# A change to a kernel

A Trainium2 kernel in raw Bass. Each change is traced through the code before it is run; then its result is given, and at the end why.

## The inputs

From the reference program:

~~~python
D_MODEL = 1024
BATCH = 1
SEQ = 256
DEPTH = 2
CHUNK = 64
GDN_HEADS = 4
GDN_DK = 128
GDN_DV = 128
CONV_K = 4
GDN_QK = GDN_HEADS * GDN_DK
GDN_V = GDN_HEADS * GDN_DV
CONV_CH = 2 * GDN_QK + GDN_V
SWA_Q_HEADS = 8
SWA_KV_HEADS = 2
SWA_HEAD_DIM = 64
SWA_Q = SWA_Q_HEADS * SWA_HEAD_DIM
SWA_KV = SWA_KV_HEADS * SWA_HEAD_DIM
WINDOW = 128
WINDOW_CHUNKS = WINDOW // CHUNK
ROT_DIM = SWA_HEAD_DIM // 4
ROPE_THETA = 500000.0
D_FF = 3584
N_EXPERTS = 8
TOP_K = 2
EPS = 1e-6
IN_SPLITS = (GDN_QK, GDN_QK, GDN_V, GDN_V, GDN_HEADS, GDN_HEADS,
             SWA_Q, SWA_KV, SWA_KV, D_MODEL, D_MODEL)
IN_WIDTH = sum(IN_SPLITS)
kernel_name = "hybrid_gdn_swa_moe_block"
~~~

The reference program's inputs, by name, type and shape:

~~~text
x: float32 [1, 256, 1024]
c: float32 [1, 1024]
positions: int32 [1, 256]
ada_w: float32 [2, 1024, 6144]
ada_b: float32 [2, 6144]
norm_mix_w: float32 [2, 1024]
norm_ffn_w: float32 [2, 1024]
w_in: float32 [2, 1024, 4872]
conv_w: float32 [2, 4, 1536]
a_log: float32 [2, 4]
dt_bias: float32 [2, 4]
gdn_norm_w: float32 [2, 128]
sinks: float32 [2, 8]
w_a_out: float32 [2, 512, 1024]
w_b_out: float32 [2, 512, 1024]
w_mix_out: float32 [2, 1024, 1024]
ffn_w_gate: float32 [1, 1024, 3584]
ffn_w_up: float32 [1, 1024, 3584]
ffn_w_down: float32 [1, 3584, 1024]
router_w: float32 [1, 1024, 8]
router_b: float32 [1, 8]
moe_w_gate: float32 [1, 8, 1024, 3584]
moe_w_up: float32 [1, 8, 1024, 3584]
moe_w_down: float32 [1, 8, 3584, 1024]
final_norm_w: float32 [1024]
~~~

## The kernel

This version passes the check below. Parts that the changes do not touch are left out, as marked.

~~~python
import math
from contextlib import ExitStack
import numpy as np
import concourse.bass as bass
from concourse import mybir
F32 = mybir.dt.float32
F32R = mybir.dt.float32r
BF16 = mybir.dt.bfloat16
I32 = mybir.dt.int32
ALU = mybir.AluOpType
ACT = mybir.ActivationFunctionType
AX = mybir.AxisListType
P = 128
# ... lines 14 to 17 left out
def build_program(nc, x, c, positions, ada_w, ada_b, norm_mix_w, norm_ffn_w, w_in, conv_w, a_log,
# ... lines 19 to 22 left out
    L = ada_w.shape[0]
    KO = D // P
# ... lines 25 to 32 left out
    F = ffn_w_gate.shape[2]
    E = moe_w_gate.shape[1]
    FC = F // 512
# ... lines 36 to 43 left out
    RAWW = T + PAD
# ... lines 45 to 61 stand in the diff
            units.append((("wb", l, cc), True))
        for cc in range(2):
# ... lines 64 to 78 stand in the diff
    split_keys = [k for k, pe_ in units if pe_]
# ... lines 80 to 86 stand in the diff
        moe_units += [("g", fc, 0), ("g", fc, 1), ("u", fc, 0), ("u", fc, 1)]
        if fc > 0:
            moe_units += [("d", fc - 1, 0), ("d", fc - 1, 1)]
    moe_units += [("d", FC - 1, 0), ("d", FC - 1, 1)]
    mp = {k: n for n, k in enumerate(moe_units)}
# ... lines 92 to 95 left out
    def unit_dram(key):
        kind, l = key[0], key[1]
        if kind == "ada":
            q, kh = key[2:]
# ... lines 100 to 110 left out
        if kind == "mix":
            cc, kh = key[2:]
# ... lines 113 to 119 left out
    with ctx:
        def sb(name, shape, dt=F32, where=ctx):
            return where.enter_context(nc.sbuf_tensor(name, shape, dt))
        def sem(name):
# ... lines 124 to 131 stand in the diff
        ident = sb("ident", [P, P])
        ones = sb("ones", [P, P])
# ... lines 134 to 137 left out
        am0 = sb("am0", [P, P], BF16)
# ... lines 139 to 144 stand in the diff
        one_c = sb("one_c", [P, 1])
# ... lines 146 to 167 left out
        def wk(at, *shape):
            n = int(np.prod(shape))
            v = work[:, at:at + n]
            if len(shape) == 2:
                return v.rearrange("p (a b) -> p a b", a=shape[0])
            if len(shape) == 3:
                return v.rearrange("p (a b c) -> p a b c", a=shape[0], b=shape[1])
# ... lines 175 to 181 stand in the diff
        rw_raw = wk(14784, KO * E)
# ... lines 183 to 217 left out
        y_tmp = wk(11008, 4, T)
# ... lines 219 to 224 stand in the diff
        f_hi = [sb(f"f_hi{i}", [P, 2, T], F32R, gf) for i in range(2)]
# ... lines 226 to 238 stand in the diff
        e_xf = sb("e_xf", [P, KO, P], F32, ge)
        xg_hi = sb("xg_hi", [P, KO, P], F32R, ge)
        xg_lo = sb("xg_lo", [P, KO, P], F32R, ge)
        e_g = [sb(f"e_g{i}", [P, 512], F32, ge) for i in range(2)]
        e_h = [sb(f"e_h{i}", [P, 512], F32, ge) for i in range(2)]
        h_hi = [sb(f"h_hi{i}", [P, 4, P], F32R, ge) for i in range(2)]
        h_lo = [sb(f"h_lo{i}", [P, 4, P], F32R, ge) for i in range(2)]
        e_y = sb("e_y", [P, D], F32, ge)
        e_p = sb("e_p", [P, TB, P], F32, ge)
# ... lines 248 to 254 stand in the diff
        lg = sb("lg", [P, 12, TB, E], F32, ge)
        rsm = sb("rsm", [P, 24, E], F32, ge)
        slot_of = sb("slot_of", [P, TB, E + 4], F32, ge)
        wt_of = sb("wt_of", [P, TB, E + 4], F32, ge)
        cur = sb("cur", [P, 4, TB], F32, ge)
        metaf = sb("metaf", [P, 4], F32, ge)
        ge.close()
        landed = [sem(f"landed{i}") for i in range(RING)]
        taken = sem("taken")
# ... lines 264 to 276 left out
        small_hi = sem("small_hi")
# ... lines 278 to 283 stand in the diff
        rstd_s = sem("rstd_ready")
# ... lines 285 to 340 left out
        gate_s = sem("gates_ready")
# ... lines 342 to 344 left out
        xf_s = sem("channel_mixer_added")
# ... lines 346 to 355 left out
        fs_s = sem("ffn_silu")
        fh_s = sem("ffn_hidden")
# ... lines 358 to 369 left out
        xg_s = sem("xg_ready")
# ... lines 371 to 385 left out
        landed_at, level = [], [0] * RING
        for u, (key, _) in enumerate(units):
# ... lines 388 to 390 left out
        COL_AB, COL_C, COL_GN = P, P + L * 48, P + L * 48 + KO
# ... lines 392 to 402 left out
        def _(sp):
# ... lines 404 to 417 left out
            def load(u):
                key = units[u][0]
# ... lines 420 to 453 left out
            def expert_loads(item, e):
                for n, (kind, fc, half) in enumerate(moe_units):
                    sp.wait_ge(taken, U0 + n - RING + 1 + item * MU)
# ... lines 457 to 469 left out
            n_items = sp.value_load(meta[0:1, 0:1], min_val=E, max_val=E + 3)
# ... lines 471 to 479 left out
        def _(pool):
            n_chain = [0]
            def link(ins):
                n_chain[0] += 1
                ins.then_inc(pool_c, 1)
                pool.wait_ge(pool_c, n_chain[0])
            def keep(view, pattern, base, mult, op=ALU.is_ge, fill=0.0):
                link(pool.affine_select(out=view, in_=view, compare_op=op, fill=fill, base=base,
                                        pattern=pattern, channel_multiplier=mult))
# ... lines 489 to 494 stand in the diff
                               pattern=[[-1, P]], channel_multiplier=1).then_inc(consts, 1)
# ... lines 496 to 499 left out
            pool.tensor_copy(one_c[:], ones[:, 0:1]).then_inc(consts, 1)
# ... lines 501 to 506 left out
            for lev in range(7):
# ... lines 508 to 513 left out
                first = w if lev < 6 else 0
# ... lines 515 to 525 left out
            for l in range(L):
# ... lines 527 to 535 left out
                pool.tensor_tensor(x2, pr[2], pr[3], ALU.add).then_inc(rot_s, 1)
# ... lines 537 to 544 left out
        def _(act):
            n_chain = [0]
            def link(ins):
                n_chain[0] += 1
                ins.then_inc(act_c, 1)
                act.wait_ge(act_c, n_chain[0])
            done = [0]
            def hi(n, u_wait, ring_slot, buf, free):
                act.wait_ge(landed[ring_slot], u_wait)
                if free is not None:
                    act.wait_ge(split_used, free)
                act.copy(w_hi[buf][:], ring[:, ring_slot, :]).then_inc(hi_ready, 1)
            def ahead(key, by=1):
                upto = min(s_of[key] + by, S0 - 1)
# ... lines 559 to 569 stand in the diff
                                   ACT.Square, accum_out=stat[:, tb:tb + 1]).then_inc(ssq, 1)
# ... lines 571 to 573 left out
            def h_high(m, tmp):
                for kp in range(4):
                    act.wait_ge(hmod, 4 * m + kp + 1)
                    act.copy(hT_hi[:, 2 * kp:2 * kp + 2, :], tmp[:, 2 * kp:2 * kp + 2, :]).then_inc(h_hi_s, 1)
            act.wait_ge(cols_s, 1)
            act.activation(c_silu[:], cols[:, COL_C:COL_C + KO], ACT.Silu).then_inc(csil, 1)
            act.wait_ge(rope_pre, 1)
            act.activation(rope[:].rearrange("p t k e -> p (t k e)"), ang[:, 5, :], ACT.Sin).then_inc(rope_s, 1)
            act.copy(ba_hi[:].rearrange("p l k n -> p (l k n)"), ba_raw).then_inc(small_hi, 1)
            act.copy(rw_hi[:].rearrange("p k n -> p (k n)"), rw_raw).then_inc(small_hi, 1)
            for l in range(L):
                if l == 0:
# ... lines 586 to 593 stand in the diff
                    act.activation(qkv[:, 2 * j:2 * j + 2, :], cv[j % 2], ACT.Silu).then_inc(qkv_s, 1)
# ... lines 595 to 600 left out
                for j in range(6):
# ... lines 602 to 604 left out
                    act.copy(raw[j % 2][:, :, PAD:], ps[j % 2][:].rearrange("p (a b) -> p a b", a=2)).then_inc(raw_s, 1)
# ... lines 606 to 608 left out
                for j in (6, 7):
                    product(("qkvz", l, j))
                    act.activation(qkv[:, 2 * j:2 * j + 2, :].rearrange("p a b -> p (a b)"), ps[j % 2][:],
                                   ACT.Silu).then_inc(qkv_s, 1)
                product(("swq", l, 1))
                for tb in range(TB):
                    act.copy(a_qk[:, tb, 0:NQH, :].rearrange("p (j g) d -> p g j d", g=G),
                             ps[2 + tb][:].rearrange("p (g j d) -> p g j d", g=G, j=J)).then_inc(sw_s, 1)
                product(("swkv", l))
                for tb in range(TB):
                    act.copy(a_qk[:, tb, NQH:NQH + G, :],
                             ps[tb][:, 0:P].rearrange("p (g d) -> p g d", g=G)).then_inc(sw_s, 1)
                    act.copy(a_v[:, tb, :], ps[tb][:, P:2 * P]).then_inc(sw_s, 1)
# ... lines 622 to 640 left out
                act.copy(a_kT, ps[2][:, 0:T]).then_inc(att_a, 1)
# ... lines 642 to 671 left out
                                   ACT.Exp).then_inc(exps_s, 1)
# ... lines 673 to 679 stand in the diff
                    act.copy(dst.rearrange("p h d -> p (h d)"), ps[2 + n][:]).then_inc(tok_s, 1)
                for j in range(5):
                    gate(j)
                for n in range(NCH):
                    rows = slice((n % 2) * CHUNK, (n % 2 + 1) * CHUNK)
                    if n < 3:
                        ahead(("gate", l, 5 + n), 0)
                    act.wait_ge(vn_ps, NCH * l + n + 1)
                    act.copy(v_new[rows].rearrange("p h d -> p (h d)"), ps[5][rows, :]).then_inc(vn_s, 1)
                    act.wait_ge(o_ps, NCH * l + n + 1)
                    act.copy(OT[:, :, n * CHUNK:(n + 1) * CHUNK],
# ... lines 691 to 696 stand in the diff
# ... lines 697 to 703 left out
                act.copy(oa_hi[:], OT).then_inc(oa_h, 1)
                for cc in range(2):
                    ahead(("wb", l, cc), 1)
                    act.wait_ge(yb_s, 4 * l + 3 + cc)
                    act.copy(hT_hi[:, 4 * cc:4 * cc + 4, :], y_sum[:, 4 * cc:4 * cc + 4, :]).then_inc(y_hi_s, 1)
                ahead(("mix", l, 1, 1), 1)
                act.wait_ge(mix_s, 4 * (l + 1))
                if l == 0:
                    ahead(("fg", 0), 1)
# ... lines 713 to 733 stand in the diff
# ... lines 734 to 737 left out
            act.copy(xg_hi[:], e_xf[:]).then_inc(xgh_s, 1)
            act.copy(stat[:, 9:10], one_c[:]).then_inc(ms_s, 1)
            act.wait_ge(route_s, 1)
            n_items = act.value_load(meta[0:1, 0:1], min_val=E, max_val=E + 3)
            def copy_y(i):
                act.wait_ge(cb_ps, 4 * i + 1)
                act.wait_ge(split_used, S0 + MU * i)
                for n in range(2):
                    act.copy(e_y[:, n * 512:(n + 1) * 512], ps[6 + n][:]).then_inc(y_c, 1)
            with act.Fori(0, n_items) as i:
                def split(p):
                    act.wait_ge(landed[p % RING],
                                16 * (MU // RING) * i + (level[p % RING] + 16 * (p // RING + 1)))
                    act.wait_ge(split_used, MU * i + (S0 + p - NS_MOE + 1))
                    act.copy(w_hi[p % NS_MOE][:], ring[:, p % RING, :]).then_inc(hi_ready, 1)
# ... lines 753 to 755 left out
                for p, (kind, fc, half) in enumerate(moe_units):
                    if p + 2 < MU:
                        split(p + 2)
                    if kind == "g" and half == 1:
                        act.wait_ge(split_used, MU * i + (S0 + p + 1))
                        act.wait_ge(mh_s, FC * i + max(fc, 1))
                        act.activation(e_g[fc % 2][:], ps[2 * (fc % 2)][:], ACT.Silu).then_inc(ms_s, 1)
                    f = turned_after.get(p)
                    if f is not None:
                        act.wait_ge(mt_ps, FC * i + (f + 2))
                        act.wait_ge(split_used, MU * i + (S0 + (mp[("d", f - 2, 1)] + 1 if f >= 2 else 0)))
                        act.copy(h_hi[f % 2][:].rearrange("p a b -> p (a b)"), ps[4][:]).then_inc(mhh_s, 1)
                    if (kind, fc, half) == ("d", FC - 2, 1):
                        act.wait_ge(ga_s, 2 * i + 4)
                        act.wait_ge(split_used, MU * i + (S0 + mp[("u", FC - 1, 1)] + 1))
                        act.copy(xg_hi[:], e_xf[:]).then_inc(xgh_s, 1)
            copy_y(n_items)
            act.wait_ge(xf_s, 2)
            norm(4, e_tmp)
        @block.tensor
        def _(pe):
# ... lines 777 to 780 left out
            def by_channel(o, wh, wl, xh, xl, start, stop):
                pe.matmul(o, wh, xh, start=start, stop=False)
                pe.matmul(o, wh, xl, start=False, stop=False)
# ... lines 784 to 792 stand in the diff
# ... lines 793 to 799 left out
            def two_blocks(key, bank):
                wh, wl = parts(key, KO)
                for t in range(2):
                    for ko in range(KO):
                        ins = by_channel(ps[bank][:, t * T:(t + 1) * T], wh[:, ko, t * P:(t + 1) * P],
                                         wl[:, ko, t * P:(t + 1) * P], hT_hi[:, ko, :], hT_lo[:, ko, :],
                                         ko == 0, ko == KO - 1)
                ins.then_inc(split_used, 1)
            def gate_row(n, dg, banks):
                pe.wait_ge(gtd_s, n)
                for k in range(2):
                    ins = pe.matmul(ps[banks[k]][:], ones[:],
                                    dg[:, 4 * k:4 * k + 4, :].rearrange("p a b -> p (a b)"), start=True, stop=True)
                ins.then_inc(gt_ps, 1)
            pe.wait_ge(consts, 1)
            pe.wait_ge(setup_in, SETUP_IN)
# ... lines 816 to 833 stand in the diff
# ... lines 834 to 838 left out
# ... lines 839 to 845 stand in the diff
                    two_blocks(("qkvz", l, j), j % 2)
# ... lines 847 to 950 left out
                for n in range(4):
                    src = (vT, kT)[n // 2]
                    for h in range(H):
# ... lines 954 to 959 stand in the diff
                        if lev > 1:
                            pe.wait_ge(xx_s, 10 * l + 2 * (lev - 2) + tb + 1)
                        for h in range(H):
                            n = tb * H + h
# ... lines 964 to 972 stand in the diff
                            n = tb * H + h
                            if lev < 5:
# ... lines 975 to 980 left out
                for n in range(NCH):
# ... lines 982 to 1007 left out
                    if n < NCH - 1:
                        for h in range(H):
# ... lines 1010 to 1017 stand in the diff
                                    start=True, stop=True)
                ins.then_inc(on_ps, 1)
                pe.wait_ge(gate_s, 8 * (l + 1))
                for br, (xh, xl, ready) in enumerate(((oa_hi, oa_lo, oa_s), (ob_hi, ob_lo, att_d))):
                    pe.wait_ge(ready, (l + 1) * (NATT_D if br else 1))
                    for cc in range(2):
# ... lines 1024 to 1026 left out
                        for t in range(4):
                            bank = ps[4 * br + 2 * cc + t // 2]
# ... lines 1029 to 1035 left out
                for cc in range(2):
                    for kh in range(2):
                        wh, wl = parts(("mix", l, cc, kh), 4)
                        pe.wait_ge(y_s, 2 * l + kh + 1)
# ... lines 1040 to 1045 left out
                if l == 0:
                    turn_x(1, f_xn)
                    pe.wait_ge(h_s, 8)
                    def f_down(i):
                        wh, wl = parts(("fd", i), 2)
                        pe.wait_ge(fhl_s, i + 1)
                        for tb in range(TB):
                            for hf in range(2):
                                for ft in range(2):
                                    cs = slice(hf * 512, (hf + 1) * 512)
                                    ins = by_token(ps[4 + 2 * tb + hf][:], f_hi[i % 2][:, ft, tokens(tb)],
                                                   f_lo[i % 2][:, ft, tokens(tb)], wh[:, ft, cs], wl[:, ft, cs],
# ... lines 1058 to 1073 stand in the diff
                for ko in range(KO):
# ... lines 1075 to 1078 left out
            pe.matmul(ps[3][:, 0:P], ones[:], upper[:], start=True, stop=True).then_inc(logit_ps, 1)
# ... lines 1080 to 1082 left out
            pe.matmul(ps[5][:, E:2 * E], ones[:], sel[0], start=True, stop=False).then_inc(cb_ps, 1)
            pe.matmul(ps[5][:, E:2 * E], upper[:], sel[1], start=False, stop=True)
            pe.matmul(ps[5][:, 2 * E:3 * E], ones[:], sel[0], start=True, stop=False)
            pe.matmul(ps[5][:, 2 * E:3 * E], ones[:], sel[1], start=False, stop=True).then_inc(pos_ps, 1)
            pe.wait_ge(route_s, 1)
            n_items = pe.value_load(meta[0:1, 0:1], min_val=E, max_val=E + 3)
# ... lines 1089 to 1108 left out
            with pe.Fori(0, n_items) as i:
                for p, (kind, fc, half) in enumerate(moe_units):
                    b = p % NS_MOE
                    pe.wait_ge(taken, MU * i + (U0 + p + 1))
                    if kind in "gu":
# ... lines 1114 to 1118 left out
                        bank = ps[2 * (fc % 2) + (kind == "u")]
# ... lines 1120 to 1123 left out
                    else:
                        if half == 0:
                            pe.wait_ge(mhl_s, FC * i + (fc + 2))
# ... lines 1127 to 1140 left out
                    if f is not None:
                        pe.wait_ge(mh_s, FC * i + (f + 2))
                        pe.wait_ge(mhl_s, FC * i + (f + 1))
# ... lines 1144 to 1156 left out
                    if p == mp[("g", 4, 1)]:
# ... lines 1158 to 1164 stand in the diff
            def mark(ins):
# ... lines 1166 to 1168 left out
            def link(ins):
                dve.wait_ge(dve_c, mark(ins))
            def f32(t):
                return t.bitcast(F32)
# ... lines 1173 to 1175 left out
            def take(u):
                key = units[u][0]
# ... lines 1178 to 1190 stand in the diff
                    if kh == 0 and kk == 0:
                        ins = dve.tensor_scalar(acc, w[:, kk, :], ck, None, ALU.mult)
                    else:
                        ins = dve.scalar_tensor_tensor(acc, w[:, kk, :], ck, acc, ALU.mult, ALU.add)
                    if kk < 3:
                        link(ins)
                    else:
                        ins.then_inc(taken, 1)
            def take_upto(u):
                while done[0] <= u:
                    take(done[0])
                    done[0] += 1
            def ahead(key, by=1):
                take_upto(u_of[split_keys[min(s_of[key] + by, S0 - 1)]])
            def product(key, by=1):
                ahead(key, by)
                dve.wait_ge(split_used, s_of[key] + 1)
# ... lines 1208 to 1232 left out
            def gate_diag(n, l, v, dg):
                dve.tensor_tensor(dg, wide(ident[:], [P, KO, P], 1),
                                  wide(adac[:, l, v * KO:(v + 1) * KO], [P, KO, P], 2), ALU.mult).then_inc(gtd_s, 1)
            def gate_copy(n, gt, banks):
                dve.wait_ge(gt_ps, n)
                for k in range(2):
                    ins = dve.tensor_copy(gt[:, k * 512:(k + 1) * 512], ps[banks[k]][:])
                link(ins)
            dve.wait_ge(prm_t, 1)
            dve.tensor_copy(cols[:], ps[0][:, 0:2 * P]).then_inc(cols_s, 1)
# ... lines 1243 to 1266 left out
                              f32(ba_hi[:]).rearrange("p l k n -> p (l k n)"), ALU.subtract).then_inc(small_lo, 1)
# ... lines 1268 to 1279 stand in the diff
                dve.wait_ge(h_s, 8 * l + 4)
# ... lines 1281 to 1288 left out
                for j in range(6):
# ... lines 1290 to 1294 left out
                    for tap in range(CTAPS):
                        for t in range(2):
# ... lines 1297 to 1300 left out
                            else:
                                dve.wait_ge(dve_c, at[t])
                                ins = dve.scalar_tensor_tensor(cv[j % 2][:, t, :], src, cols[:, cc:cc + 1],
                                                               cv[j % 2][:, t, :], ALU.mult, ALU.add)
                            if tap == CTAPS - 1 and t == 1:
                                ins.then_inc(conv_s, 1)
                            else:
                                at[t] = mark(ins)
                ahead(("swkv", l), 1)
                dve.wait_ge(rinv_s, l + 1)
                dve.scalar_tensor_tensor(qT, qT, float(DK) ** -0.5, rinv[:, 0:4, :], ALU.mult, ALU.mult)
                dve.tensor_tensor(kT, kT, rinv[:, 4:8, :], ALU.mult).then_inc(qkn_s, 1)
                dve.wait_ge(beta_e, l + 1)
                link(dve.tensor_scalar(gb[:, 0], gb[:, 0], 1.0, None, ALU.add))
                dve.reciprocal(gb[:, 1], gb[:, 0])
                link(dve.scalar_tensor_tensor(gb[:, 2], gb[:, 2], 0.0, gb[:, 4], ALU.max, ALU.add))
# ... lines 1317 to 1327 left out
                for tb in range(TB):
                    keys, per = P * (tb + 1), 4 // (tb + 1)
                    am = (am0, am1)[tb]
                    for n in range(NQH // per):
                        t = T_SCORE[tb] + n
                        dve.wait_ge(att_ps, NTASK * l + t + 1)
                        dve.scalar_tensor_tensor(a_s[:, n * per:(n + 1) * per, 0:keys],
                                                 ps[t % 4][:].rearrange("p (h k) -> p h k", h=per), float(DH) ** -0.5,
                                                 wide(am[:], [P, per, keys], 1), ALU.mult, ALU.add).then_inc(att_d, 1)
                    dve.wait_ge(att_d, NATT_D * l + (2, 8)[tb])
                    link(dve.tensor_reduce(smax[:, 0, :], a_s[:, :, 0:keys], AX.X, ALU.max))
# ... lines 1339 to 1344 stand in the diff
                    dve.tensor_tensor(a_s[:, :, 0:keys], a_s[:, :, 0:keys],
# ... lines 1346 to 1368 left out
                dve.tensor_tensor(kT, kT, ED, ALU.mult)
                dve.tensor_tensor(KB, KB, EG, ALU.mult)
                dve.tensor_copy(egl[:], EG.rearrange("p h (n c) -> p h n c", c=CHUNK)[:, :, :, CHUNK - 1])
                dve.tensor_tensor(qT, qT, EG, ALU.mult).then_inc(kgb_s, 1)
                dve.wait_ge(l0_ps, l + 1)
                for tb in range(TB):
                    ins = dve.tensor_tensor(U[:, tb * H:(tb + 1) * H, :],
                                            ps[6 + tb][:].rearrange("p (h c) -> p h c", h=H),
                                            wide(lev_mask[:, 0, :], [P, H, P], 1), ALU.mult)
                link(ins)
                eye = wide(ident[:], [P, TB * H, P], 1)
# ... lines 1380 to 1382 left out
                for lev in range(1, 6):
                    ahead(("gate", l, lev - 1), 1)
                    for tb in range(TB):
                        heads = slice(tb * H, (tb + 1) * H)
                        dve.wait_ge(u_ps, 10 * l + 2 * (lev - 1) + tb + 1)
                        if lev > 1:
                            dve.wait_ge(xu_ps, 10 * l + 2 * (lev - 2) + tb + 1)
                        dve.tensor_tensor(U[:, heads, :], ps[4 + tb][:].rearrange("p (h c) -> p h c", h=H),
                                          wide(lev_mask[:, lev, :], [P, H, P], 1), ALU.mult).then_inc(u_s, 1)
                    for tb in range(TB):
                        heads = slice(tb * H, (tb + 1) * H)
                        dve.wait_ge(xu_ps, 10 * l + 2 * (lev - 1) + tb + 1)
# ... lines 1395 to 1400 left out
                for n in range(NCH):
# ... lines 1402 to 1408 left out
                    if n < NCH - 1:
# ... lines 1410 to 1413 left out
                        else:
                            dve.wait_ge(st_s, 3 * l + n)
                            for h in range(H):
# ... lines 1417 to 1422 stand in the diff
                link(dve.scalar_tensor_tensor(OT, OT, gn, o_r, ALU.mult, ALU.mult))
# ... lines 1424 to 1426 left out
                dve.wait_ge(gate_s, 8 * (l + 1))
                for br in range(2):
                    for cc in range(2):
                        product((("wa", "wb")[br], l, cc), 1)
                        for n in range(2):
                            got = ps[4 * br + 2 * cc + n][:].rearrange("p (a b) -> p a b", a=2)
                            gate = gate_sb[:, 8 * br + 4 * cc + 2 * n:8 * br + 4 * cc + 2 * n + 2, :]
# ... lines 1434 to 1450 left out
                for cc in range(2):
# ... lines 1452 to 1456 left out
                    for tb in range(TB):
                        dve.tensor_tensor(xs[:, tb, cs], xs[:, tb, cs], m_xt[:, tb, :], ALU.add).then_inc(mix_s, 1)
                dve.wait_ge(mix_s, 4 * (l + 1))
                if l == 0:
# ... lines 1461 to 1478 stand in the diff
                            ins = dve.tensor_tensor(f_xn[:, tb, cs], ps[4 + 2 * tb + hf][:], f_gt[:, cs], ALU.mult)
                            if hf == 1:
                                link(ins)
                        ins = dve.tensor_tensor(xs[:, tb, :], xs[:, tb, :], f_xn[:, tb, :], ALU.add)
                        if tb == TB - 1:
                            ins.then_inc(xf_s, 1)
                    dve.wait_ge(xf_s, 1)
# ... lines 1486 to 1504 left out
            dve.tensor_tensor(lg[:, 6], lg[:, 2], lg[:, 4], ALU.add).then_inc(sel_s, 1)
# ... lines 1506 to 1573 left out
            n_items = dve.value_load(meta[0:1, 0:1], min_val=E, max_val=E + 3)
            with dve.Fori(0, n_items) as i:
# ... lines 1576 to 1581 left out
                for p, (kind, fc, half) in enumerate(moe_units):
# ... lines 1583 to 1591 left out
                    if kind == "u" and half == 1:
                        dve.wait_ge(ms_s, FC * i + (fc + 2))
                        dve.wait_ge(split_used, MU * i + (S0 + p + 1))
                        dve.wait_ge(mt_ps, FC * i + max(fc, 1))
# ... lines 1596 to 1598 left out
                    if f is not None:
                        dve.wait_ge(mhh_s, FC * i + (f + 1))
# ... lines 1601 to 1610 left out
                    if (kind, fc, half) == ("d", FC - 2, 1):
# ... lines 1612 to 1618 stand in the diff
            dve.tensor_tensor(xs[:], xs[:], e_acc[:], ALU.add).then_inc(xf_s, 1)
            dve.wait_ge(xf_s, 2)
# ... lines 1621 to 1630 left out
def kernel(**inputs):
# ... lines 1632 to 1635 left out
    for name in INPUTS:
        a = np.ascontiguousarray(inputs[name])
        arrays[f"in_{name}_dram"] = a
        args.append(nc.dram_tensor(f"in_{name}_dram", a.shape, mybir.dt.from_np(a.dtype),
                                   kind="ExternalInput").ap())
    shape = tuple(inputs["x"].shape)
    args.append(nc.dram_tensor("out_dram", shape, F32, kind="ExternalOutput").ap())
# ... lines 1643 to 1645 left out
~~~

## The check

Each version is built for the chip and then run in the instruction-level simulator with its race detector on. The run must end, and the outputs must be finite and agree with the reference within bounds. A version can fail by a data race, a semaphore race, a deadlock, NaN or inf, wrong values, a read of memory that it has not written, or a refusal by the build. The simulator fills memory that was never written with NaN and refuses most reads of bytes that still belong to an earlier tile.

## Change 1, to the kernel above

~~~diff
--- before.py
+++ after.py
@@ -45,17 +45,26 @@
     RING = 6
     UW = 2048
     units = []
-    for q in range(12):
+    NQ, NQA = 12, 4
+    for q in range(NQA):
         for kh in range(2):
             units.append((("ada", 0, q, kh), False))
+    ada0 = [("ada", 0, q, kh) for q in range(NQA, NQ) for kh in range(2)]
+    def ada_units(n):
+        for _ in range(n):
+            units.append((ada0.pop(0), False))
     def mixer_units(l):
         for j in range(8):
             units.append((("qkvz", l, j), True))
         for kh in range(2):
             units.append((("swq", l, kh), True))
         units.append((("swkv", l), True))
+        if l == 0:
+            ada_units(5)
         for j in range(8):
             units.append((("gate", l, j), True))
+            if l == 0:
+                ada_units(1 if j < 5 else 2)
         for cc in range(2):
             units.append((("wa", l, cc), True))
         for cc in range(2):
@@ -64,15 +73,16 @@
             for kh in range(2):
                 units.append((("mix", l, cc, kh), True))
     mixer_units(0)
-    ada1 = [("ada", 1, q, kh) for q in range(12) for kh in range(2)]
+    ada1 = [("ada", 1, q, kh) for q in range(NQ) for kh in range(2)]
     for i in range(2 * FC):
         units.append((("fg", i), True))
+        if ada1:
+            units.append((ada1.pop(0), False))
         units.append((("fu", i), True))
+        if ada1:
+            units.append((ada1.pop(0), False))
         if i > 0:
             units.append((("fd", i - 1), True))
-        for _ in range(2):
-            if ada1:
-                units.append((ada1.pop(0), False))
     units.append((("fd", 2 * FC - 1), True))
     mixer_units(1)
     u_of = {k: n for n, (k, _) in enumerate(units)}
@@ -80,7 +90,16 @@
     s_of = {k: n for n, k in enumerate(split_keys)}
     U0, S0 = len(units), len(split_keys)
     MU = 6 * FC
-    NS_PRE, NS_MOE = 2, 3
+    NS_MIX, NS_FFN, NS_MOE = 2, 3, 3
+    buf_of, free_at, last_in, n_ffn = [], [], {}, 0
+    for s, k in enumerate(split_keys):
+        if k[0] in ("fg", "fu", "fd"):
+            b, n_ffn = n_ffn % NS_FFN, n_ffn + 1
+        else:
+            b = s % NS_MIX
+        buf_of.append(b)
+        free_at.append(last_in[b] + 1 if b in last_in else None)
+        last_in[b] = s
     assert not ada1 and U0 % RING == 0 and MU % RING == 0 and S0 % NS_MOE == 0 and MU % NS_MOE == 0
     moe_units = []
     for fc in range(FC):
@@ -124,8 +143,8 @@
             return ctx.enter_context(nc.semaphore(name))
         ps = [ctx.enter_context(nc.psum_tensor(f"bank{b}", [P, 512], F32)) for b in range(8)]
         ring = sb("ring", [P, RING, UW])
-        w_hi = [sb(f"w_hi{i}", [P, UW], F32R) for i in range(NS_PRE)]
-        w_lo = [sb(f"w_lo{i}", [P, UW], F32R) for i in range(NS_PRE)]
+        w_hi = [sb(f"w_hi{i}", [P, UW], F32R) for i in range(NS_MIX)]
+        w_lo = [sb(f"w_lo{i}", [P, UW], F32R) for i in range(NS_MIX)]
         xs = sb("xs", [P, TB, D])
         hT_hi = sb("hT_hi", [P, KO, T], F32R)
         hT_lo = sb("hT_lo", [P, KO, T], F32R)
@@ -139,6 +158,9 @@
         am1 = sb("am1", [P, 2 * P], BF16)
         cols = sb("cols", [P, 2 * P])
         c_silu = sb("c_silu", [P, KO])
+        ada_acc = sb("ada_acc", [P, 2, 512])
+        ada_rows = sb("ada_rows", [P, 512])
+        pick = sb("pick", [P, 2 * NQ - 1])
         adac = sb("adac", [P, L, 48])
         wsc = sb("wsc", [P, KO])
         eps_c = sb("eps_c", [P, 1])
@@ -175,7 +197,6 @@
             return v
         m_xn = wk(0, TB, D)
         m_tmp = wk(4096, KO, T)
-        m_acc = wk(8192, 12, 512)
         prm_a = wk(14400, P)
         prm_b = wk(14528, P)
         ba_raw = wk(14656, L * KO * 8)
@@ -219,6 +240,8 @@
         m_gt = wk(2048, D)
         m_dg = wk(3072, KO, P)
         m_xt = wk(13056, 2, 512)
+        w_hi.append(sb("w_hi2", [P, UW], F32R))
+        w_lo.append(sb("w_lo2", [P, UW], F32R))
         gf = ExitStack()
         f_xn = sb("f_xn", [P, TB, D], F32, gf)
         f_tmp = sb("f_tmp", [P, KO, T], F32, gf)
@@ -226,13 +249,10 @@
         f_lo = [sb(f"f_lo{i}", [P, 2, T], F32R, gf) for i in range(2)]
         f_g = [sb(f"f_g{i}", [P, 2, T], F32, gf) for i in range(2)]
         f_h = sb("f_h", [P, 2, T], F32, gf)
-        f_acc = sb("f_acc", [P, 12, 512], F32, gf)
         f_gt = sb("f_gt", [P, D], F32, gf)
         f_dg = sb("f_dg", [P, KO, P], F32, gf)
         gf.close()
         ge = ExitStack()
-        w_hi.append(sb("w_hi2", [P, UW], F32R, ge))
-        w_lo.append(sb("w_lo2", [P, UW], F32R, ge))
         e_xn = sb("e_xn", [P, TB, D], F32, ge)
         e_tmp = sb("e_tmp", [P, KO, T], F32, ge)
         e_acc = sb("e_acc", [P, TB, D], F32, ge)
@@ -248,7 +268,6 @@
         e_pw = sb("e_pw", [P, TB, P], F32, ge)
         e_pwT = sb("e_pwT", [P, T], F32, ge)
         e_gt = sb("e_gt", [P, D], F32, ge)
-        e_dg = sb("e_dg", [P, KO, P], F32, ge)
         fw_row = sb("fw_row", [P, D], F32, ge)
         upper = sb("upper", [P, P], F32, ge)
         slots = sb("slots", [P, P], F32, ge)
@@ -278,6 +297,9 @@
         small_lo = sem("small_lo")
         rope_pre = sem("rope_angles")
         rope_s = sem("rope_ready")
+        ada_used = sem("ada_acc_used")
+        ada_sum = sem("ada_rows_in_psum")
+        ada_row = sem("ada_rows_ready")
         ada_ps = sem("ada_cols_in_psum")
         ada_s = sem("ada_cols_ready")
         ssq = sem("square_sums")
@@ -489,6 +511,8 @@
             pool.memset(prm_b, 0.0).then_inc(zeroed, 1)
             pool.memset(eps_c[:], EPS)
             pool.memset(one_c[:], 1.0)
+            link(pool.memset(pick[:], 0.0))
+            pool.memset(pick[:, NQ - 1:NQ], 1.0)
             link(pool.memset(ones[:], 1.0))
             link(pool.memset(ident[:], 0.0))
             pool.affine_select(out=ident[:], in_=ident[:], compare_op=ALU.not_equal, fill=1.0, base=0,
@@ -559,11 +583,14 @@
                 while done[0] <= upto:
                     s = done[0]
                     u = u_of[split_keys[s]]
-                    hi(s, landed_at[u], u % RING, s % NS_PRE, s - NS_PRE + 1 if s >= NS_PRE else None)
+                    hi(s, landed_at[u], u % RING, buf_of[s], free_at[s])
                     done[0] += 1
             def product(key, by=1):
                 ahead(key, by)
                 act.wait_ge(split_used, s_of[key] + 1)
+            def ada_copy(n, bank):
+                act.wait_ge(ada_sum, n)
+                act.copy(ada_rows[0:NQ, :], ps[bank][0:NQ, :]).then_inc(ada_row, 1)
             def norm(m, tmp):
                 for tb in range(TB):
                     act.activation(tmp[:, tb * 4:(tb + 1) * 4, :].rearrange("p a b -> p (a b)"), xs[:, tb, :],
@@ -586,8 +613,9 @@
                     act.wait_ge(x_in, 16)
                 else:
                     act.wait_ge(xf_s, 1)
-                    act.wait_ge(ada_ps, l + 1)
                 norm(2 * l, m_tmp)
+                if l == 0:
+                    ada_copy(1, 0)
                 h_high(2 * l, m_tmp)
                 def silu_of(j):
                     act.wait_ge(conv_s, 6 * l + j + 1)
@@ -673,7 +701,7 @@
                 def gate(j):
                     product(("gate", l, j))
                     act.activation(gate_sb[:, 2 * j:2 * j + 2, :].rearrange("p a b -> p (a b)"),
-                                   ps[j % 2][:], ACT.Sigmoid).then_inc(gate_s, 1)
+                                   ps[0][:], ACT.Sigmoid).then_inc(gate_s, 1)
                 for n in range(4):
                     act.wait_ge(tok_ps, 4 * l + n + 1)
                     dst = (v_tok, k_tok)[n // 2][:, n % 2]
@@ -691,6 +719,8 @@
                              ps[7][:, 0:H * CHUNK].rearrange("p (h c) -> p h c", h=H)).then_inc(o_s, 1)
                     if n < 3:
                         gate(5 + n)
+                if l == 0:
+                    ada_copy(2, 1)
                 ahead(("wa", l, 1), 0)
                 act.wait_ge(o_s, NCH * (l + 1))
                 act.activation(o_sq, OT, ACT.Square).then_inc(osq_s, 1)
@@ -713,21 +743,22 @@
                     norm(1, f_tmp)
                     h_high(1, f_tmp)
                     def f_silu(i):
-                        product(("fg", i))
+                        product(("fg", i), 2)
                         if i >= 2:
                             act.wait_ge(fh_s, i - 1)
-                        act.activation(f_g[i % 2][:].rearrange("p a b -> p (a b)"), ps[2 * (i % 2)][:],
+                        act.activation(f_g[i % 2][:].rearrange("p a b -> p (a b)"), ps[0][:],
                                        ACT.Silu).then_inc(fs_s, 1)
                     def f_high(i):
                         if i >= 2:
-                            ahead(("fd", i - 2), 1)
                             act.wait_ge(split_used, s_of[("fd", i - 2)] + 1)
                         act.wait_ge(fh_s, i + 1)
                         act.copy(f_hi[i % 2][:], f_h[:]).then_inc(fhh_s, 1)
                     for i in range(2 * FC):
                         f_silu(i)
-                        ahead(("fu", i), 1)
+                        ahead(("fu", i), 2)
                         f_high(i)
+                        if i == NQ:
+                            ada_copy(3, 3)
                     ahead(("qkvz", 1, 0), 0)
             act.wait_ge(mix_s, 4 * L)
             norm(3, e_tmp)
@@ -784,9 +815,19 @@
                 return pe.matmul(o, wl, xh, start=False, stop=stop)
             def parts(key, k):
                 pe.wait_ge(taken, u_of[key] + 1)
-                b = s_of[key] % NS_PRE
+                b = buf_of[s_of[key]]
                 return (w_hi[b][:].rearrange("p (k n) -> p k n", k=k),
                         w_lo[b][:].rearrange("p (k n) -> p k n", k=k))
+            def ada_piece(l, q, bank, first, last):
+                pe.wait_ge(taken, u_of[("ada", l, q, 1)] + 1)
+                pe.matmul(ps[bank][0:NQ, :], pick[:, NQ - 1 - q:2 * NQ - 1 - q], ada_acc[:, (NQ * l + q) % 2, :],
+                          start=first, stop=last).then_inc(ada_sum if last else ada_used, 1)
+            def ada_turn(n, bank):
+                pe.wait_ge(ada_row, n)
+                for t in range(4):
+                    ins = pe.transpose(ps[bank][:, NQ * t:NQ * (t + 1)], ada_rows[0:NQ, t * P:(t + 1) * P],
+                                       ident[0:NQ, 0:NQ])
+                ins.then_inc(ada_ps, 1)
             def tokens(tb):
                 return slice(tb * P, (tb + 1) * P)
             def turn_x(m, xn):
@@ -816,18 +857,11 @@
             pe.transpose(ps[0][:, 0:P], prm_a, ident[:])
             pe.transpose(ps[0][:, P:2 * P], prm_b, ident[:]).then_inc(prm_t, 1)
             for l in range(L):
-                if l == 1:
-                    pe.wait_ge(fh_s, 2 * FC)
-                    pe.wait_ge(xf_s, 1)
-                else:
+                if l == 0:
                     pe.wait_ge(cols_s, 1)
-                acc = m_acc if l == 0 else f_acc
-                for q in range(12):
-                    pe.wait_ge(taken, u_of[("ada", l, q, 1)] + 1)
-                    for t in range(4):
-                        ins = pe.matmul(ps[0][:, 4 * q + t:4 * q + t + 1], acc[:, q, t * P:(t + 1) * P],
-                                        ones[:, 0:1], start=True, stop=True)
-                ins.then_inc(ada_ps, 1)
+                    for q in range(NQA):
+                        ada_piece(0, q, 0, q == 0, q == NQA - 1)
+                    ada_turn(1, 0)
                 turn_x(2 * l, m_xn)
                 pe.wait_ge(h_s, 4 * (2 * l) + 4)
                 pe.wait_ge(small_lo, 2)
@@ -839,7 +873,8 @@
                 def l2(j):
                     pe.wait_ge(sq_s, 4 * l + j + 1)
                     pe.matmul(ps[4 + j][:], ones[:], sq[j % 2], start=True, stop=True).then_inc(l2_ps, 1)
-                pe.wait_ge(ada_s, l + 1)
+                if l == 0:
+                    pe.wait_ge(ada_s, 1)
                 for j in range(8):
                     if j >= 2:
                         pe.wait_ge(raw_s, 6 * l + min(j - 1, 6))
@@ -954,6 +989,9 @@
                         ins = pe.transpose(ps[2 + n][:, h * P:(h + 1) * P], src[:, h, tokens(n % 2)], ident[:])
                     ins.then_inc(tok_ps, 1)
                 pe.wait_ge(tok_s, 4 * (l + 1))
+                if l == 0:
+                    for q in (4, 5):
+                        ada_piece(0, q, 1, q == 4, False)
                 pe.wait_ge(inv0, l + 1)
                 for lev in range(1, 6):
                     for tb in range(TB):
@@ -964,9 +1002,11 @@
                             ins = pe.matmul(ps[4 + tb][:, h * P:(h + 1) * P], LT[:, n, :], X[:, n, :],
                                             start=True, stop=True)
                         ins.then_inc(u_ps, 1)
-                    if lev > 2:
-                        pe.wait_ge(gate_s, 8 * l + lev - 2)
-                    two_blocks(("gate", l, lev - 1), (lev - 1) % 2)
+                    if lev > 1:
+                        pe.wait_ge(gate_s, 8 * l + lev - 1)
+                    two_blocks(("gate", l, lev - 1), 0)
+                    if l == 0 and lev in (2, 4):
+                        ada_piece(0, 5 + lev // 2, 1, False, False)
                     for tb in range(TB):
                         pe.wait_ge(u_s, 10 * l + 2 * (lev - 1) + tb + 1)
                         for h in range(H):
@@ -1010,8 +1050,13 @@
                             ins = pe.matmul(ps[6][:, h * P:(h + 1) * P], k_tok[rows, tb, h, :], v_new[rows, h, :],
                                             start=True, stop=True)
                         ins.then_inc(su_ps, 1)
-                        pe.wait_ge(gate_s, 8 * l + 4 + n)
-                        two_blocks(("gate", l, 5 + n), (5 + n) % 2)
+                        pe.wait_ge(gate_s, 8 * l + 5 + n)
+                        two_blocks(("gate", l, 5 + n), 0)
+                        if l == 0:
+                            ada_piece(0, 8 + n, 1, False, False)
+                if l == 0:
+                    ada_piece(0, 11, 1, False, True)
+                    ada_turn(2, 1)
                 pe.wait_ge(osq_s, l + 1)
                 for n in range(2):
                     ins = pe.matmul(ps[4 + n][:], ones[:], o_sq[:, 2 * n:2 * n + 2, :].rearrange("p a b -> p (a b)"),
@@ -1058,16 +1103,20 @@
                                                    i == 0 and ft == 0, i == 2 * FC - 1 and ft == 1)
                         ins.then_inc(split_used, 1)
                     for i in range(2 * FC):
-                        if i >= 2:
-                            pe.wait_ge(fs_s, i - 1)
-                        two_blocks(("fg", i), 2 * (i % 2))
-                        if i >= 2:
-                            pe.wait_ge(fh_s, i - 1)
-                        two_blocks(("fu", i), 2 * (i % 2) + 1)
+                        if i:
+                            pe.wait_ge(fs_s, i)
+                        two_blocks(("fg", i), 0)
+                        if i:
+                            pe.wait_ge(fh_s, i)
+                        two_blocks(("fu", i), 1)
                         if i:
                             f_down(i - 1)
+                        if i < NQ:
+                            ada_piece(1, i, 3, i == 0, i == NQ - 1)
+                        if i == NQ:
+                            ada_turn(3, 3)
                     f_down(2 * FC - 1)
-                    gate_row(2, f_dg, (0, 1))
+                    gate_row(2, f_dg, (2, 3))
             turn_x(3, e_xn)
             pe.wait_ge(h_s, 16)
             for tb in range(TB):
@@ -1158,7 +1207,7 @@
                         gather(1, 2 * i + 3)
             for k in range(4):
                 combine(n_items, k)
-            gate_row(4, e_dg, (0, 1))
+            gate_row(4, e_xf, (0, 1))
         @block.vector
         def _(dve):
             n_chain = [0]
@@ -1178,13 +1227,21 @@
                 if key[0] != "ada":
                     s = s_of[key]
                     dve.wait_ge(hi_ready, s + 1)
-                    dve.tensor_tensor(w_lo[s % NS_PRE][:], ring[:, u % RING, :], f32(w_hi[s % NS_PRE][:]),
+                    dve.tensor_tensor(w_lo[buf_of[s]][:], ring[:, u % RING, :], f32(w_hi[buf_of[s]][:]),
                                       ALU.subtract).then_inc(taken, 1)
                     return
                 l, q, kh = key[1:]
-                acc = (m_acc if l == 0 else f_acc)[:, q, :]
+                n = NQ * l + q
+                acc = ada_acc[:, n % 2, :]
                 dve.wait_ge(landed[u % RING], landed_at[u])
-                dve.wait_ge(taken, u)
+                if kh == 0 and n >= 2:
+                    dve.wait_ge(ada_used, n - 1 - (n - 2 >= NQA - 1) - (n - 2 >= NQ - 1))
+                    if n - 2 == NQA - 1:
+                        dve.wait_ge(ada_sum, 1)
+                    if n - 2 == NQ - 1:
+                        dve.wait_ge(ada_sum, 2)
+                if kh == 1:
+                    dve.wait_ge(taken, u_of[("ada", l, q, 0)] + 1)
                 w = ring[:, u % RING, :].rearrange("p (k n) -> p k n", k=4)
                 for kk in range(4):
                     ck = c_silu[:, 4 * kh + kk:4 * kh + kk + 1]
@@ -1268,12 +1325,17 @@
             dve.tensor_tensor(rw_lo[:].rearrange("p k n -> p (k n)"), rw_raw,
                               f32(rw_hi[:]).rearrange("p k n -> p (k n)"), ALU.subtract).then_inc(small_lo, 1)
             dve.wait_ge(csil, 1)
-            take_upto(u_of[("ada", 0, 11, 1)])
+            def ada_columns(n, l, bank, q0, q1):
+                dve.wait_ge(ada_ps, n)
+                dve.tensor_tensor(adac[:, l, 4 * q0:4 * q1].rearrange("p (q t) -> p q t", t=4),
+                                  ps[bank][:, 0:48].rearrange("p (t q) -> p q t", t=4)[:, q0:q1],
+                                  cols[:, COL_AB + 48 * l + 4 * q0:COL_AB + 48 * l + 4 * q1]
+                                  .rearrange("p (q t) -> p q t", t=4), ALU.add).then_inc(ada_s, 1)
+            take_upto(u_of[("ada", 0, NQA - 1, 1)])
             for l in range(L):
-                dve.wait_ge(ada_ps, l + 1)
-                dve.tensor_tensor(adac[:, l, :], ps[0][:, 0:48], cols[:, COL_AB + 48 * l:COL_AB + 48 * (l + 1)],
-                                  ALU.add).then_inc(ada_s, 1)
-                dve.wait_ge(ada_s, l + 1)
+                if l == 0:
+                    ada_columns(1, 0, 0, 0, NQA)
+                    dve.wait_ge(ada_s, 1)
                 norm(2 * l, m_xn)
                 modulate(2 * l, m_tmp)
                 ahead(("qkvz", l, 0), 1)
@@ -1339,6 +1401,8 @@
                     link(dve.tensor_tensor(smax[:, 1, :], smax[:, 0, :], sink_rows[:, l, :], ALU.max))
                     dve.tensor_tensor(smax[:, 3, :], sink_rows[:, l, :], smax[:, 1, :], ALU.subtract)
                     dve.tensor_scalar(smax[:, 0, :], smax[:, 1, :], -1.0, None, ALU.mult).then_inc(mx_s, 1)
+                    if l == 0:
+                        take_upto(u_of[("ada", 0, 4 + tb, 1)])
                     dve.wait_ge(pe_s, TB * l + tb + 1)
                     link(dve.tensor_tensor(smax[:, 1, :], smax[:, 2, :], smax[:, 3, :], ALU.add))
                     link(dve.reciprocal(smax[:, 2, :], smax[:, 1, :]))
@@ -1417,6 +1481,9 @@
                                 ins = dve.scalar_tensor_tensor(state[:, h, :], state[:, h, :], egl[:, h, n:n + 1],
                                                                ps[6][:, h * P:(h + 1) * P], ALU.mult, ALU.add)
                             ins.then_inc(st_s, 1)
+                if l == 0:
+                    ada_columns(2, 0, 1, NQA, NQ)
+                    dve.wait_ge(ada_s, 2)
                 ahead(("wa", l, 1), 0)
                 dve.wait_ge(on_s, l + 1)
                 gn = cols[:, COL_GN + l:COL_GN + l + 1]
@@ -1461,18 +1528,21 @@
                     norm(1, f_xn)
                     modulate(1, f_tmp)
                     for i in range(2 * FC):
-                        ahead(("fg", i), 1)
+                        ahead(("fg", i), 2)
                         dve.wait_ge(fs_s, i + 1)
-                        product(("fu", i), 1)
+                        product(("fu", i), 2)
                         if i:
                             dve.wait_ge(fhh_s, i)
                         dve.tensor_tensor(f_h[:].rearrange("p a b -> p (a b)"), f_g[i % 2][:].rearrange("p a b -> p (a b)"),
-                                          ps[2 * (i % 2) + 1][:], ALU.mult).then_inc(fh_s, 1)
+                                          ps[1][:], ALU.mult).then_inc(fh_s, 1)
                         dve.wait_ge(fhh_s, i + 1)
                         dve.tensor_tensor(f_lo[i % 2][:], f_h[:], f32(f_hi[i % 2][:]), ALU.subtract).then_inc(fhl_s, 1)
-                    gate_diag(2, 0, 5, f_dg[:])
+                        if i == NQ:
+                            ada_columns(3, 1, 3, 0, NQ)
+                            dve.wait_ge(ada_s, 3)
+                            gate_diag(2, 0, 5, f_dg[:])
                     product(("fd", 2 * FC - 1), 1)
-                    gate_copy(2, f_gt, (0, 1))
+                    gate_copy(2, f_gt, (2, 3))
                     for tb in range(TB):
                         for hf in range(2):
                             cs = slice(hf * 512, (hf + 1) * 512)
@@ -1612,7 +1682,8 @@
                         gathered_low(i + 2)
             for k in range(4):
                 combined(n_items, k)
-            gate_diag(4, 1, 5, e_dg[:])
+            dve.wait_ge(xg_s, n_items + 1)
+            gate_diag(4, 1, 5, e_xf[:])
             gate_copy(4, e_gt, (0, 1))
             dve.wait_ge(cb_s, 4 * n_items + 5)
             link(dve.tensor_tensor(e_acc[:], e_acc[:], wide(e_gt[:], [P, TB, D], 1), ALU.mult))
~~~

### Trace

1. The diff, in order.
- Units: four layer-0 `ada` pieces (n=0..3) lead. The other 16 units go 5 after `swkv` and 11 among the gates. Layer-1 pieces go between `fg`, `fu` and `fd`.
- `NS_MIX, NS_FFN` with `buf_of`, `free_at`: a third buffer pair for FFN units.
- SBUF: `ada_acc` (2 slots), `ada_rows`, `pick` added; `m_acc`, `f_acc`, `e_dg` removed; `w_hi2`, `w_lo2` moved out of `ge`.
- Semaphores `ada_used`, `ada_sum`, `ada_row` added.
- Pool: `pick` memsets.
- ScalarE: `hi` by `buf_of`; `ada_copy` at three places; gate and FFN reads of bank 0; one `ada_ps` wait removed.
- TensorE: `ada_piece`, `ada_turn`; banks 0, 1, 3 reused; gates on bank 0; `gate_row(2)` on banks 2, 3; `e_xf` for `e_dg`.
- VectorE: `take` with the `ada_used` waits; `ada_columns`; `take_upto` inside attention; FFN reads of bank 1; a wait on `xg_s` before `e_xf` is written.

2. Unit counts. The mixer has 8+2+1+8+2+2+4 = 27 split units. `ada0` holds 8·2 = 16, and 5 + 5·1 + 3·2 = 16 are popped. FC = 7, so the FFN offers 28 places for 24 `ada1` units. U0 keeps its value and S0 = 27+42+27 = 96, divisible by 3. The asserts hold.

3. Buffer rotation. `fg0` is s=27 in buffer 0, whose last holder is s=26, so `free_at` = 27. ScalarE at `ahead(("mix", l, 1, 1), 1)` waits for the last mix product. That product needs only s=26, whose split and subtraction precede s=27 on both engines. At the far end s=69 gets buffer 1, last held by n_ffn=40 (s=67), giving 68. This closes.

4. `pick`. The slice `NQ - 1 - q:2 * NQ - 1 - q` starts at 11-q, and column 11 holds the one, so slice column q is one: row q of the output receives the partition sum. The output is 12 partitions by 512 fp32, one bank. Rows 4 to 11 of the first group receive zeros, so `ada_copy(1, 0)` reads only written rows. The transpose gives column 12t+q, and `"p (t q) -> p q t"` puts it back at 4q+t. Values agree.

5. Who guards `ada_acc`? Piece n reuses the slot of m = n-2. Every piece increments `ada_used` except the last of a group (m=3, 11, 23), which increments `ada_sum`. The wait `n - 1 - (n - 2 >= NQA - 1) - (n - 2 >= NQ - 1)` gives:
- n=2: 1 (piece 0).
- n=4: 3 (pieces 0 to 2).
- n=5: m=3, so 3, plus `ada_sum` ≥ 1.
- n=6: m=4, so 5-1 = 4 (pieces 0, 1, 2, 4).
The counts are exact, and the Trainium skill states that matmuls complete in program order, so there is no overwrite. What remains is whether each wait can be met at the place where VectorE meets it.

6. First trips. `take_upto(u_of[("ada", 0, NQA - 1, 1)])` takes n=0..3. n=2 needs piece 0 and n=3 needs piece 1. TensorE issues them after `cols_s`, which VectorE has already raised. ScalarE's `ada_copy(1, 0)` follows its own square sums. Part of `norm` is left out, but nothing printed makes it wait on VectorE here. Then `ada_turn(1, 0)` and `ada_columns(1, ...)`. No cycle shows.

7. Middle trips: which VectorE line first reaches n=4, 5, 6? The new line in attention, `take_upto(u_of[("ada", 0, 4 + tb, 1)])`, suggests n=4 at tb=0 and n=5 at tb=1. But `ahead` is `take_upto(u_of[split_keys[min(s_of[key] + by, S0 - 1)]])`, and `take_upto` takes every unit up to that index, `ada` units included. `split_keys` holds only units flagged True. Before attention, right after the convolution loop, VectorE runs `ahead(("swkv", l), 1)`. `swkv` is s=10, so the target is s=11, `("gate", 0, 0)`. With `ada_units(5)` between the two, the unit order is swkv, (4,0), (4,1), (5,0), (5,1), (6,0), gate 0. All five are taken there, and the later `take_upto` lines find nothing left.

8. Values at that call. n=4 waits for `ada_used` ≥ 3, met by pieces 0 to 2. n=5 waits for 3 and `ada_sum` ≥ 1, met. Unit (6,0) has kh=0 and n=6, so it waits for `ada_used` ≥ 4. The fourth increment can come only from piece 4, because piece 3 raised `ada_sum`.

9. Can TensorE issue piece 4 meanwhile? It stands after `pe.wait_ge(tok_s, 4 * (l + 1))`, in `for q in (4, 5): ada_piece(0, q, 1, ...)`. `tok_s` = 4 needs ScalarE's four copies `.then_inc(tok_s, 1)`. In ScalarE's program those follow `ACT.Exp).then_inc(exps_s, 1)`, the softmax exponentials. VectorE produces their inputs in the attention block: `a_s` by `scalar_tensor_tensor(a_s[...])` with `att_d`, and the negated maxima with `mx_s`. That block comes after the stuck `ahead`. The precise wait before the Exp is left out, but the scores it consumes do not exist until VectorE has run those lines.

10. Is there a second way round? The token transposes for n=2, 3 read `kT`, which VectorE scales by `rinv` in `...then_inc(qkn_s, 1)`, also after the stuck call. No other printed line increments `ada_used`; ScalarE's `ahead` handles only split units and cannot stand in. VectorE is a strict FIFO, so nothing behind the wait can run ahead. The cycle is: VectorE waits for piece 4, TensorE waits for `tok_s`, ScalarE waits for the scores, and the scores stand behind VectorE's wait. It does not depend on timing.

11. Remaining places, briefly. `act.copy(ada_rows...)` from bank 1 and bank 3 follows `ada_sum`. Gates all on bank 0 wait `gate_s` 8l+lev-1 and 8l+5+n, one reader per write. In the FFN, bank 0 waits `fs_s` ≥ i and bank 1 waits `fh_s` ≥ i. Whether bank 1 is free of attention reads at piece 4 rests on left-out TensorE lines. `gate_diag` writes `e_xf` only after `xg_s`. SBUF growth is 4096+2048+92 bytes less 4096 of `e_dg`; the total cannot be formed.

12. Ranking. The circular wait of steps 7 to 10 is met in layer 0 before attention, on every schedule, ahead of any output. The open points of step 11 (bank 1 and space) are only possible. The forecast is a hang: VectorE at `dve.wait_ge(ada_used, 4)` for unit (6,0), which `ahead(("swkv", l), 1)` pulls in because the fifth `ada` unit stands before gate 0.

Verdict before the run: it deadlocks (chance of passing: 4 in 100).

### Result

The version deadlocked.

~~~text
DeadlockException: Deadlock detected!
simulate(): machine quiescent with 40 timeline(s) still parked — deadlock:
  core 0 I-1116: parked on SemWait { wait: SyncWait { sync_type: semaphore, id: 179, ant_name: Some("swa_copied"), wait_mode: sem_ge_imm, wait_value: Some(12), wait_reg: None }, receive_overhead_ns: 35 }
  core 0 I-124: parked on SemWait { wait: SyncWait { sync_type: semaphore, id: 106, ant_name: Some("taken"), wait_mode: sem_ge_imm, wait_value: Some(24), wait_reg: None }, receive_overhead_ns: 0 }
  core 0 I-1262: parked on SemWait { wait: SyncWait { sync_type: semaphore, id: 184, ant_name: Some("row_max_ready"), wait_mode: sem_ge_imm, wait_value: Some(1), wait_reg: None }, receive_overhead_ns: 8 }
[cut]
~~~

## Trying a fix

Steps 7 to 10 found it. `taken` below 24 means unit 23, `("ada", 0, 6, 0)`, is the stuck take; `row_max_ready` below 1 is likely `mx_s`, behind it. The message is cut. That unit must follow gate 0; `NQ` - 1 gets its own take before `ada_columns(2, ...)`.

~~~diff
--- before.py
+++ after.py
@@ -61,9 +61,9 @@
         units.append((("swkv", l), True))
         if l == 0:
-            ada_units(5)
+            ada_units(4)
         for j in range(8):
             units.append((("gate", l, j), True))
             if l == 0:
-                ada_units(1 if j < 5 else 2)
+                ada_units(1 if j < 4 else 2)
         for cc in range(2):
             units.append((("wa", l, cc), True))
@@ -1483,4 +1483,5 @@
                             ins.then_inc(st_s, 1)
                 if l == 0:
+                    take_upto(u_of[("ada", 0, NQ - 1, 1)])
                     ada_columns(2, 0, 1, NQA, NQ)
                     dve.wait_ge(ada_s, 2)
~~~

The units still sum to 16: 4 + 4·1 + 4·2. The call before attention now stops after pieces 4, 5 and gate 0. Piece 6 is completed by the take up to gate 2 at `lev` 2, piece 7 up to gate 4 at `lev` 4, piece 8 up to gate 5 at `lev` 5, each before its product. The added take is idle if the left-out loop lines took piece 11. Bank 1 readers and SBUF space stay open. Chance of passing: 77 in 100.

The patched version passed the check.

The run confirms that the deadlock is gone and the outputs agree; it was not run on a chip. The patch cures the fault and gives up one `ada` unit's place before gate 0. "`taken` below 24 means unit 23" is too strong: a wait for 24 shows only a count under 24. "Must follow gate 0" is too: a shorter look-ahead would leave the unit in place. The added take guards against left-out loop lines, and no run tested it alone.

## Why change 1 failed

The deciding rule comes from the code: a wait must not precede, on its own queue, work that its increment depends on. Before the change every layer-0 `ada` unit led the list and each piece had its own part of `m_acc`, so taking an `ada` unit waited for no TensorE product. The Trainium skill says VectorE and ScalarE are strict FIFO and matmuls keep program order, so a chip would hang too (not run).

The trace in hindsight. The forecast was right. Steps 7 and 8 decided it: the look-ahead reaches unit (6,0), which needs a fourth `ada_used`. One label in step 9 is doubtful: the printed Exp raises `exps_s`, but VectorE's softmax lines wait for `pe_s`, so that Exp is probably not the softmax one, which then stands on left-out lines. The cycle does not depend on the label, since step 10's `kT` route leads back to VectorE as well, though TensorE's wait for the scaled `kT` is left out too.

Step 9 rested on a left-out wait before the softmax Exp; the message likely supplies it as `row_max_ready` ≥ 1. "TensorE waits for `tok_s`" is not shown: TensorE may be parked earlier, on left-out lines, with the cycle unchanged.

Step 11's doubts on bank 1 and space were not reached as faults. The failing version built, and the patched version keeps those bank and buffer lines and passed, so the check did not object to them. Step 11's byte count is only that of the part with the expert tiles: it leaves out the removed `f_acc` and the moved `w_hi2` and `w_lo2`, which change the FFN part.

To carry over. When units are inserted into a list that a look-ahead consumes by index, list every unit that each existing call now takes. Check that each new wait inside can be met by work not queued behind that call.
